# A change to a kernel

A Trainium2 kernel in raw Bass. Each change is traced through the code before it is run; then its result is given, and at the end why.

## The inputs

From the reference program:

~~~python
D_MODEL = 1024
BATCH = 1
SEQ = 128
DEPTH = 2
DEC_BATCH = 1
DEC_SEQ = 256
PAST_LEN = 128
GRID_W = 64
HEAD_DIM = 64
D_ATT = D_MODEL // 2
D_CMLP = D_MODEL // 4
D_CONV = D_MODEL - D_ATT - D_CMLP
D_MIX = D_ATT + D_CMLP + D_CONV
H_ATT = D_ATT // HEAD_DIM
H_CMLP = D_CMLP // HEAD_DIM
CHUNK = 128
CONV_W = 3
NA_KH = 8
NA_KW = 16
NA_QB = 16
NA_KB = 32
D_IN = 3 * D_ATT + 2 * D_CMLP + 3 * D_CONV
D_FF = 2816
N_EXPERTS = 8
TOP_K = 2
N_MOD = 6
EPS = 1e-6
NEG_INF = -1e30
N_DENSE = (DEPTH + 1) // 2
N_MOE = DEPTH // 2
kernel_name = "hybrid_natten_gmlp_shortconv_dit_step"
_drawn_inputs = setup_inputs
def setup_inputs(seed: int = 0) -> dict:
    key = jax.random.key(seed)
    ks = jax.random.split(key, 24)
    nrm = lambda k, shape, s: jax.random.normal(k, shape, jnp.float32) * s
    cache_shape = (DEC_BATCH, DEPTH, PAST_LEN, H_ATT, HEAD_DIM)
    return {
        'x_prompt': nrm(ks[0], (BATCH, SEQ, D_MODEL), 1.0),
        'x_sample': nrm(ks[1], (DEC_BATCH, DEC_SEQ, D_MODEL), 1.0),
        'cache_k': nrm(ks[2], cache_shape, 1.0),
        'cache_v': nrm(ks[3], cache_shape, 1.0),
        'c': nrm(ks[4], (DEC_BATCH, D_MODEL), 1.0),
        'c_ctx': nrm(ks[5], (D_MODEL,), 1.0),
        'w_ada': nrm(ks[6], (DEPTH, D_MODEL, N_MOD * D_MODEL), 0.5 * D_MODEL ** -0.5),
        'b_ada': nrm(ks[7], (DEPTH, N_MOD * D_MODEL), 0.01),
        'norm_g': 1.0 + nrm(ks[8], (DEPTH, 4, D_MODEL), 0.01),
        'w_in': nrm(ks[9], (DEPTH, D_MODEL, D_IN), D_MODEL ** -0.5),
        'w_out': nrm(ks[10], (DEPTH, D_MIX, D_MODEL), D_MIX ** -0.5),
        'rpb': nrm(ks[11], (DEPTH, H_ATT, 2 * NA_KH - 1, 2 * NA_KW - 1), 0.1),
        'g_v': 1.0 + nrm(ks[12], (DEPTH, D_CMLP), 0.01),
        'w_s': nrm(ks[13], (DEPTH, H_CMLP, CHUNK, CHUNK), CHUNK ** -0.5),
        'b_s': 1.0 + nrm(ks[14], (DEPTH, H_CMLP, CHUNK), 0.01),
        'w_conv': nrm(ks[15], (DEPTH, D_CONV, CONV_W), CONV_W ** -0.5),
        'w_ffn_gu': nrm(ks[16], (N_DENSE, D_MODEL, 2 * D_FF), D_MODEL ** -0.5),
        'w_ffn_d': nrm(ks[17], (N_DENSE, D_FF, D_MODEL), D_FF ** -0.5),
        'w_router': nrm(ks[18], (N_MOE, D_MODEL, N_EXPERTS), D_MODEL ** -0.5),
        'w_moe_gu': nrm(ks[19], (N_MOE, N_EXPERTS, D_MODEL, 2 * D_FF), D_MODEL ** -0.5),
        'w_moe_d': nrm(ks[20], (N_MOE, N_EXPERTS, D_FF, D_MODEL), D_FF ** -0.5),
    }
def setup_inputs(seed=0):
    import zlib
    import numpy as np
    out = dict(_drawn_inputs(seed))
    spreads = {}
    factors = {'rpb': 200.0,
     'g_v': 141.561,
     'b_s': 200.0,
     'cache_k': 8.0,
     'cache_v': 5.527,
     'norm_g': 2.875}
    for name, (base, spread) in spreads.items():
        noise = np.random.default_rng([zlib.crc32(name.encode()), seed]).standard_normal(out[name].shape)
        drawn = base * np.exp(spread * noise) if base else spread * noise
        out[name] = __import__('jax').numpy.asarray(drawn.astype(out[name].dtype))
    for name, factor in factors.items():
        out[name] = (out[name] * factor).astype(out[name].dtype)
    return out
~~~

## The kernel

This version passes the check below. Parts that the changes do not touch are left out, as marked.

~~~python
from contextlib import ExitStack
import concourse.bass as bass
from concourse import mybir
F32 = mybir.dt.float32
F32R = mybir.dt.float32r
I32 = mybir.dt.int32
U32 = mybir.dt.uint32
ALU = mybir.AluOpType
ACT = mybir.ActivationFunctionType
AX_X = mybir.AxisListType.X
P = 128
NT = 3
D = 1024
KT = D // P
DEPTH = 2
HD = 64
NH = 8
D_ATT, D_CM, D_CV = 512, 256, 256
D_IN = 3 * D_ATT + 2 * D_CM + 3 * D_CV
OQ, OK, OV = 0, D_ATT, 2 * D_ATT
OU = 3 * D_ATT
OVM = OU + D_CM
OB = OVM + D_CM
OC = OB + D_CV
OH = OC + D_CV
D_FF = 2816
FK = D_FF // P
NE = 8
N_MOD = 6
EPS = 1e-6
NEG = -1e30
GW = 64
KH, KW = 8, 16
NDR = 6
ROWS = 4
SCALE = HD ** -0.5
CHUNK = 2048
RAW = 3
SPL = 3
ADA_B = N_MOD * D // 512
WIN_B = 6
N_ADA, N_WIN, N_WOUT = 2 * ADA_B, 11, 4
GU_B = D_FF // 256
N_GU, N_WD = 2 * GU_B, FK // 2
N_FFN = N_GU + N_WD
ADA_SEQ = [0, 1, 2, 3, 4, 5, 10, 11, 6, 7, 8, 9]
HEAD = 4
ADA_IN_WIN = {w: HEAD + w - 1 for w in range(1, 1 + ADA_B - HEAD)}
ADA_IN_WD = {2 * i + 1: i for i in range(HEAD)}
# ... lines 50 to 63 left out
STREAM = stream()
PLACE = {c: n for n, c in enumerate(STREAM)}
EXP0 = len(STREAM)
assert EXP0 % RAW == 0 and N_FFN % RAW == 0
def turned(i):
    return sum(b // 2 not in (2, 5) for b in ADA_SEQ[:i + 1])
def mix_col(kt):
    return [OQ, OQ + 128, OQ + 256, OQ + 384, OU, OU + 128, OB, OB + 128][kt]
def build(nc, x_prompt, x_sample, cache_k, cache_v, c, c_ctx, w_ada, b_ada, norm_g, w_in, w_out, rpb,
          g_v, w_s, b_s, w_conv, w_ffn_gu, w_ffn_d, w_router, w_moe_gu, w_moe_d,
          y_prompt, y_sample, new_k, new_v, x_park, rpb_pad):
    with ExitStack() as ctx:
        ctx.enter_context(nc.allow_non_contiguous_dma(reason="a few small vectors go to columns"))
        def sb(name, shape, dt=F32):
            return ctx.enter_context(nc.sbuf_tensor(name, shape, dt))
        def sem(name):
            return ctx.enter_context(nc.semaphore(name))
# ... lines 81 to 107 left out
        def at(name, off, shape, dt=F32):
            n = 4
            for s in shape[1:]:
                n *= s
            end[0] = max(end[0], arena + off + n)
            assert arena + off + n <= nc.sbuf_usable_end, (name, arena + off + n, nc.sbuf_usable_end)
            return nc.alloc_sbuf_tensor_at(name, shape, dt, offset=arena + off)
        hf = at("hf", 0, [P, KT, NT * P])
        pr = at("pr", 0, [P, NT, D_IN])
        qT = at("qT", 33792, [P, 4, NT * P])
# ... lines 118 to 125 left out
        cS = at("cS", 70656, [P, KT, P], F32R)
        ws = at("ws", 68608, [P, 4, P])
        wsT = at("wsT", 68608, [P, 4, P])
        gvb = at("gvb", 64512, [P, D_CM])
        wcb = at("wcb", 71680, [P, D_CV, 3])
        bs = at("bs", 74752, [P, 4])
        gate_m = at("gate_m", 74784, [P, D])
        shift = at("shift", 78912, [P, 4, P])
        win_mask = at("win_mask", 80960, [P, GW])
        hhi = at("hhi", 0, [P, FK, NT * P], F32R)
        hlo = at("hlo", 33792, [P, FK, NT * P], F32R)
        pg = at("pg", 67584, [P, NT, 256])
        perm = at("perm", 70656, [P, NT, NT * P])
        yhi = at("yhi", 0, [P, NT, D], F32R)
        ylo = at("ylo", 12288, [P, NT, D], F32R)
        permT = at("permT", 76928, [P, NT, NT * P], F32R)
        wr = at("wr", 33792, [P, KT, NE])
        lg = at("lg", 34048, [P, NT, NE])
        m8 = at("m8", 34144, [P, NT, NE])
        ix = at("ix", 34240, [P, NT, NE], U32)
        ixf = at("ixf", 34336, [P, NT, NE])
        hot = at("hot", 34432, [P, NT, NE])
        ge = at("ge", 34528, [P, NT, 4])
        hot1 = at("hot1", 34624, [P, NT, NE])
        rt = at("rt", 75264, [P, NE + 1, 3, NT])
        cnt = at("cnt", 75616, [P, NE])
        ntile = at("ntile", 75648, [P, NE + 1], I32)
        cur = at("cur", 75712, [P, 3, NT])
        gate_e = at("gate_e", 75776, [P, NT])
        ones = at("ones", 75904, [P, P])
        before = at("before", 76416, [P, P])
        pad = at("pad", 60416, [P, 127])
        ps = ctx.enter_context(nc.psum_tensor("ps", [P, 8, 512], F32))
# ... lines 159 to 180 left out
        s_xn = sem("s_xn")
        s_tr = sem("s_tr")
        s_hf = sem("s_hf")
        s_xhi = sem("s_xhi")
        s_xlo = sem("s_xlo")
# ... lines 186 to 225 left out
        s_back = sem("s_back")
        s_wr = sem("s_wr")
        s_bt = sem("s_bt")
        s_btc = sem("s_btc")
        s_lg = sem("s_lg")
        s_rt = sem("s_rt")
        s_rte = sem("s_rte")
        s_hot = sem("s_hot")
        s_cur = sem("s_cur")
        s_gte = sem("s_gte")
        s_tri = sem("s_tri")
        s_pos = sem("s_pos")
        s_nt = sem("s_nt")
        s_perm = sem("s_perm")
        s_ga = sem("s_ga")
        s_ghi = sem("s_ghi")
        s_glo = sem("s_glo")
        s_yhi = sem("s_yhi")
        s_ylo = sem("s_ylo")
        s_pmt = sem("s_pmt")
        s_pmc = sem("s_pmc")
        s_scm = sem("s_scm")
        s_acc = sem("s_acc")
        s_out = sem("s_out")
        N_CONST = 11
        SPLITS_IN_GATHER = {2: 1, 5: 2}
        GATHER_BANK = [6, 7, 0, 1, 2, 3, 4, 5]
        UNITS = [(t, h) for t in range(NT) for h in range(0, NH, 2)]
        NU = len(UNITS)
        def chunk_src(n):
            def rows(w, k):
                w = w.rearrange("(k p) n -> p k n", p=P)
                return [w[:, 0:k // 2, :], w[:, k // 2:k, :]], k
            kind, l, j = STREAM[n]
            b, h = divmod(j, 2)
            if kind == "ada":
                b = ADA_SEQ[b]
                return rows(w_ada[l, 512 * h:512 * h + 512, 512 * b:512 * b + 512], 4)
            if kind == "win":
                if b == 5:
                    return rows(w_in[l, :, 2560:2816], 8)
# ... lines 267 to 270 left out
        def ada_stage(l, i):
            return f if l and i < HEAD else stage
        def ffn_src(gu, dn, j):
            if j < N_GU:
                b, h = divmod(j, 2)
                v = gu.rearrange("(k p) n -> p k n", p=P)
                return [v[:, 4 * h:4 * h + 4, o + 256 * b:o + 256 * b + 256] for o in (0, D_FF)], 0
            q = j - N_GU
            v = dn.rearrange("(k p) n -> p k n", p=P)
            return [v[:, 2 * q:2 * q + 1, :], v[:, 2 * q + 1:2 * q + 2, :]], 2
        def raw_parts(i, k):
            if k == 0:
                v = raw[i][:, :].rearrange("p (k n) -> p k n", k=4)
                return [v[:, :, 0:256], v[:, :, 256:512]]
            v = raw[i][:, :].rearrange("p (k n) -> p k n", k=k)
            return [v[:, 0:k // 2, :], v[:, k // 2:k, :]]
        class Chain:
            def __init__(self, eng, s):
                self.eng, self.s, self.n = eng, s, 0
            def __call__(self, ins):
                self.n += 1
                ins.then_inc(self.s, 1)
                self.eng.wait_ge(self.s, self.n)
        def by_tiles(eng, T, part, e, none=None):
            with eng.If(T < 2):
                if none is not None:
                    with eng.If(T > 0):
                        part(1, e)
                    with eng.Else():
                        none()
                else:
                    part(1, e)
            with eng.Else():
                with eng.If(T < 3):
                    part(2, e)
                with eng.Else():
                    part(3, e)
        block = ctx.enter_context(nc.Block())
        @block.sync
        def _(sp):
            def load(n):
                if n >= RAW:
                    sp.wait_ge(s_lo, n - RAW + 1)
                src, k = chunk_src(n)
                for to, of in zip(raw_parts(n % RAW, k), src):
                    sp.dma_start(to, of).then_inc(s_raw[n % RAW], 16)
            sp.dma_start(sil[:, :, 0], c_ctx.rearrange("(k p) -> p k", p=P)).then_inc(s_c, 16)
# ... lines 318 to 321 left out
            sp.dma_start(x[:, 1:3, :], x_sample[0].rearrange("(t p) d -> p t d", p=P)).then_inc(s_x, 16)
            for n in range(RAW, EXP0):
                load(n)
            with sp.Fori(0, NE) as e:
                gu = w_moe_gu[0, bass.ds(e, 1), :, :].rearrange("e k n -> (e k) n")
                dn = w_moe_d[0, bass.ds(e, 1), :, :].rearrange("e k n -> (e k) n")
                for j in range(N_FFN):
                    sp.wait_ge(s_lo, e * N_FFN + (EXP0 + j - RAW + 1))
                    src, k = ffn_src(gu, dn, j)
                    for to, of in zip(raw_parts(j % RAW, k), src):
                        sp.dma_start(to, of).then_inc(s_raw[j % RAW], 16)
        @block.gpsimd
        def _(pool):
# ... lines 335 to 339 left out
            def clear_brow(l, i):
                chain(pool.memset(ada_stage(l, i)[:, 2, :], 0.0))
            def brow(l, i):
                if i >= 2:
                    pool.wait_ge(s_modr, ADA_B * l + i - 1)
                o = b_ada[l, 512 * ADA_SEQ[i]:512 * ADA_SEQ[i] + 512].offset
                pool.dma_start(ada_stage(l, i)[0:33:32, 2, 512 * (i % 2):512 * (i % 2) + 512],
                               bass.AP(b_ada.tensor, o, [[0, 2], [1, 512]])).then_inc(s_brow[i % 2], 16)
            def norm_row(l, j):
                pool.dma_start(stage[:, 1, :], bass.AP(norm_g.tensor, norm_g[l, j, :].offset, [[0, P], [1, D]])
                               ).then_inc(s_gb, 16)
# ... lines 351 to 378 left out
            for l in range(DEPTH):
                if l:
                    pool.wait_ge(s_tr, 2 * KT)
                    clear_brow(l, 0)
                    brow(l, 0)
# ... lines 384 to 421 left out
            pool.dma_start(x_park.rearrange("(t p) d -> p t d", p=P), x[:, :, :]).then_inc(s_park, 16)
            pool.dma_start(wr[:, :, :], w_router[0].rearrange("(k p) e -> p k e", p=P)).then_inc(s_wr, 16)
            chain(pool.memset(ones[:, :], 1.0))
            chain(pool.memset(before[:, :], 1.0))
# ... lines 426 to 431 left out
        def _(act):
            chain = Chain(act, s_ac)
            state = {"n": 0}
            def split(n, j=None):
                s = (n if j is None else j) % SPL
                if j is None:
                    act.wait_ge(s_raw[s], 32 * (n // RAW + 1))
                    if n >= SPL:
                        act.wait_ge(s_pe, n - SPL + 1)
                else:
                    e = n
                    act.wait_ge(s_raw[s], e * (32 * N_FFN // RAW) + 32 * ((EXP0 + j) // RAW + 1))
                    act.wait_ge(s_pe, e * N_FFN + (EXP0 + j - SPL + 1))
                act.activation(whi[s][:, :], raw[s][:, :], ACT.Copy).then_inc(s_hi, 1)
            def upto(n):
                while state["n"] <= min(n, EXP0 + 2):
                    split(state["n"])
                    state["n"] += 1
            def rms(r, t, src, junk, width):
                act.activation(junk, src, ACT.Square, accum_out=ss[:, r, t:t + 1]).then_inc(s_ss, 1)
                act.wait_ge(s_ss, NT * r + t + 1)
                act.activation(rs[:, r, t:t + 1], ss[:, r, t:t + 1], ACT.Sqrt, bias=eps[:, 0:1], scale=1.0 / width
                               ).then_inc(s_sq, 1)
            def norm(s, l, half, n_next):
                r = 5 * l + 3 * half
                flat = hf[:, :, :].rearrange("p a n -> p (a n)")
                if s == 0:
                    act.wait_ge(s_x, 32)
                    act.wait_ge(s_const, N_CONST)
                for t in range(NT):
                    if s:
                        act.wait_ge(s_xr, NT * (s - 1) + t + 1)
                    rms(r, t, x[:, t, :], flat[:, D * t:D * t + D], D)
                upto(n_next)
                act.wait_ge(s_modc, 2 * l + half + 1)
                for kt in range(KT):
                    act.wait_ge(s_tr, KT * s + kt + 1)
                    p6 = ps[:, 6 + kt % 2, :]
                    sh, sc = modc[:, 2 * half, kt, :], modc[:, 2 * half + 1, kt, :]
                    act.activation(hf[:, kt, 0:P], p6[:, 0:P], ACT.Identity, bias=sh[:, 0:1], scale=sc[:, 0:1])
                    ins = act.activation(hf[:, kt, P:3 * P], p6[:, P:3 * P], ACT.Identity,
                                         bias=sh[:, 1:2], scale=sc[:, 1:2])
                    ins.then_inc(s_hf, 1)
            def residual(s, l, half):
                r = 5 * l + 2 + 2 * half
                flat = hf[:, :, :].rearrange("p a n -> p (a n)")
                for t in range(NT):
                    if s == 3:
                        act.wait_ge(s_acc, NT * NE + NT)
                        src = f[:, t, :]
                    else:
                        if t < NT - 1:
                            act.wait_ge(s_y, 2 * s + t + 1)
                        else:
                            last = ("wout", l, N_WOUT - 1) if half == 0 else ("ffn", 0, N_FFN - 1)
                            act.wait_ge(s_pe, PLACE[last] + 1)
                        src = ps[:, 2 * t:2 * t + 2, :].rearrange("p a n -> p (a n)")
                    rms(r, t, src, flat[:, D * t:D * t + D], D)
            def gates(s):
                for i in range(4):
                    act.wait_ge(s_gt, 4 * s + i + 1)
                    act.activation(f[:, i // 2, 512 * (i % 2):512 * (i % 2) + 512], ps[:, 6 + i % 2, :], ACT.Copy
                                   ).then_inc(s_gtc, 1)
            act.wait_ge(s_c, 32)
            chain(act.activation(sil[:, :, :], sil[:, :, :], ACT.Silu))
            act.activation(silh[:, :, :], sil[:, :, :], ACT.Copy).then_inc(s_sil, 1)
            def ahead(j, e):
                if e is None:
                    upto(PLACE["ffn", 0, j])
                else:
                    while state["j"] <= j:
                        split(e, state["j"])
                        state["j"] += 1
            def gate_up(T, k, e=None):
                state["j"] = 3
                def hi(b):
                    for i in range(2):
                        act.wait_ge(s_ht, k * 2 * GU_B + 2 * b + i + 1)
                        act.activation(hhi[:, 2 * b + i, 0:P * T], ps[:, 6 + i, 0:P * T], ACT.Copy
                                       ).then_inc(s_hhi, 1)
                for b in range(GU_B):
                    ahead(2 * b + 3, e)
                    if e is None:
                        act.wait_ge(s_pe, PLACE["ffn", 0, 2 * b + 1] + 1)
                    else:
                        act.wait_ge(s_pe, e * N_FFN + (EXP0 + 2 * b + 2))
                    if b:
                        act.wait_ge(s_ht, k * 2 * GU_B + 2 * b)
                    for t in range(T):
                        ins = act.activation(pg[:, t, :], ps[:, 2 * t + b % 2, 0:256], ACT.Silu)
                    ins.then_inc(s_sg, 1)
                    if b:
                        hi(b - 1)
                ahead(N_GU + 2, e)
                hi(GU_B - 1)
            def gather(T, e, splits=()):
                for kt in range(KT):
                    if kt in splits:
                        split(e, splits[kt])
                    act.wait_ge(s_ga, e * KT + kt + 1)
                    act.activation(xhi[:, kt, 0:P * T], ps[:, GATHER_BANK[kt], 0:P * T], ACT.Copy
                                   ).then_inc(s_ghi, 1)
            def gather_next(T, e):
                gather(T, e, SPLITS_IN_GATHER)
            def expert(T, e):
                for t in range(T):
# ... lines 538 to 544 left out
                with act.If(e < NE - 1):
                    split(e + 1, 0)
                act.wait_ge(s_pe, e * N_FFN + (EXP0 + N_FFN))
                for t in range(T):
                    ins = act.activation(yhi[:, t, :], ps[:, 2 * t:2 * t + 2, :].rearrange("p a n -> p (a n)"),
                                         ACT.Copy)
                ins.then_inc(s_yhi, 1)
            upto(2 * HEAD - 3)
            for l in range(DEPTH):
                norm(2 * l, l, 0, PLACE["win", l, 0] + 1)
                for b in range(WIN_B):
                    n = PLACE["win", l, min(2 * b + 1, N_WIN - 1)]
                    upto(n + 2)
                    w = 512 if b < 5 else 256
                    for t in range(NT):
# ... lines 560 to 571 left out
                    if b == 3:
# ... lines 573 to 576 left out
                        for t in range(NT):
                            rms(5 * l + 1, t, pr[:, t, OVM:OVM + D_CM], f[:, t, 0:D_CM], D_CM)
                for i in range(0, 9, 2):
                    act.wait_ge(s_qk, 9 * l + i + 1)
# ... lines 581 to 585 left out
                def exp(u):
                    w = P if UNITS[u][0] == 0 else NT * P
                    s = u % 4
                    act.wait_ge(s_sm, NU * l + u + 1)
                    if u >= 4:
                        act.wait_ge(s_o, NU * l + u - 3)
                    for a in range(2):
                        ins = act.activation(pS[:, s, a, 0:w], pS[:, s, a, 0:w], ACT.Exp, bias=nm[:, s, 1, a:a + 1],
                                             accum_out=den[:, s, a:a + 1])
                    ins.then_inc(s_ex, 1)
                def pt_copy(u):
                    w = P if UNITS[u][0] == 0 else NT * P
                    act.wait_ge(s_pt, NU * l + u + 1)
                    if u >= 2:
                        act.wait_ge(s_pv, NU * l + u - 1)
                    act.activation(pT[:, u % 2, :, 0:w], ps[:, 4:6, 0:w], ACT.Copy).then_inc(s_ptc, 1)
# ... lines 602 to 607 left out
                    act.wait_ge(s_mt, KT * l + kt + 1)
                    act.activation(xhi[:, kt, :], ps[:, 6 + kt % 2, 0:384], ACT.Copy).then_inc(s_mhi, 1)
                n = PLACE["wout", l, N_WOUT - 1] + 2
                upto(n - 1)
                gates(2 * l)
                upto(n)
                act.wait_ge(s_kv, 32 * (l + 1))
                residual(2 * l, l, 0)
                norm(2 * l + 1, l, 1, n)
                if l == 0:
                    gate_up(NT, 0)
                    ahead(N_FFN - 1, None)
                    gates(1)
                    upto(PLACE["win", 1, 0] + 1)
                    residual(1, 0, 1)
            act.wait_ge(s_park, 16)
            for i in range(6):
                act.wait_ge(s_bt, i + 1)
                t, h = divmod(i, 2)
                act.activation(x[:, t, 512 * h:512 * h + 512], ps[:, 6 + i % 2, :], ACT.Copy).then_inc(s_btc, 1)
            act.wait_ge(s_rt, 1)
            act.activation(ge[:, :, 1], ge[:, :, 0], ACT.Exp).then_inc(s_rte, 1)
            upto(EXP0 + 2)
            act.wait_ge(s_nt, 1)
            T0 = act.value_load(ntile[0:1, 0:1], min_val=0, max_val=3)
            by_tiles(act, T0, gather, 0)
            with act.Fori(0, NE) as e:
                T = act.value_load(ntile[0:1, bass.ds(e, 1)], min_val=0, max_val=3)
                next_T = act.value_load(ntile[0:1, bass.ds(e + 1, 1)], min_val=0, max_val=3)
                by_tiles(act, T, expert, e)
                by_tiles(act, next_T, gather_next, e + 1, lambda: None)
            residual(3, 1, 1)
            for t in range(NT):
                act.wait_ge(s_xr, 9 + t + 1)
                out = y_prompt[0] if t == 0 else y_sample[0, P * (t - 1):P * t, :]
                act.dma_start(out, x[:, t, :]).then_inc(s_out, 16)
            act.wait_ge(s_out, 48)
        @block.vector
        def _(dve):
            chain = Chain(dve, s_dv)
            state = {"n": 0}
            def split(n, j=None):
                s = (n if j is None else j) % SPL
                if j is None:
                    dve.wait_ge(s_hi, n + 1)
                else:
                    dve.wait_ge(s_hi, n * N_FFN + (EXP0 + j + 1))
                dve.tensor_tensor(wlo[s][:, :], raw[s][:, :], whi[s][:, :].bitcast(F32), ALU.subtract
                                  ).then_inc(s_lo, 1)
            def upto(n):
                while state["n"] <= min(n, EXP0 + 2):
                    split(state["n"])
                    state["n"] += 1
            def inverse_rms(r, t):
                dve.wait_ge(s_sq, NT * r + t + 1)
                chain(dve.reciprocal(rs[:, r, t:t + 1], rs[:, r, t:t + 1]))
            def build_cs():
                for i in range(4):
                    src = silh[:, :, :].bitcast(F32) if i < 2 else sill[:, :, :]
                    g = i % 2
                    ins = dve.tensor_copy(cS[:, :, 32 * i:32 * i + 32], src[:, :, g:g + 1].to_broadcast([P, KT, 32]))
                ins.then_inc(s_cs, 1)
            def ada(l, i):
                n = PLACE["ada", l, 2 * i + 1]
                upto(n + 2)
                dve.wait_ge(s_pe, n + 1)
                dve.wait_ge(s_brow[i % 2], 16 * (ADA_B // 2 * l + i // 2 + 1))
# ... lines 675 to 687 left out
            def mod_columns(l, half):
                dve.wait_ge(s_colmm, turned(ADA_B) * l + HEAD * (half + 1))
                dve.wait_ge(s_gcol, 16 * 2 * DEPTH)
                m = 2 * half
                src = [ps[:, 7, 16 * i:16 * i + 16].rearrange("p (k g) -> p k g", g=2) for i in (m, m + 1)]
                dve.tensor_copy(modc[:, m, :, :], src[0])
                for g in range(2):
                    ins = dve.scalar_tensor_tensor(out=modc[:, m + 1, :, g], in0=src[1][:, :, g], scalar=1.0,
                                                   in1=gcol[:, l, half, :], op0=ALU.add, op1=ALU.mult)
                ins.then_inc(s_modc, 1)
            def norm(s, l, half):
# ... lines 699 to 704 left out
                for kt in range(KT if s < 3 else 0):
                    dve.wait_ge(s_hf, KT * s + kt + 1)
                    dve.tensor_copy(xhi[:, kt, :], hf[:, kt, :]).then_inc(s_xhi, 1)
                    dve.wait_ge(s_xhi, KT * s + kt + 1)
                    dve.tensor_tensor(xlo[:, kt, :], hf[:, kt, :], xhi[:, kt, :].bitcast(F32), ALU.subtract
                                      ).then_inc(s_xlo, 1)
            def residual(s, l, half):
                r = 5 * l + 2 + 2 * half
                for t in range(NT):
                    g = min(t, 1)
                    inverse_rms(r, t)
                    if s == 3:
                        dve.wait_ge(s_gt, 12 + g + 1)
                        dve.wait_ge(s_back, 16)
                        y, z1 = f[:, t, :], f[:, t, :]
                        gate = ps[:, 2 * g:2 * g + 2, :].rearrange("p a n -> p (a n)")
                    else:
                        dve.wait_ge(s_gtc, 4 * s + 4)
                        y, z1 = ps[:, 2 * t:2 * t + 2, :].rearrange("p a n -> p (a n)"), f[:, 2, :]
                        gate = f[:, g, :]
                    chain(dve.scalar_tensor_tensor(out=z1, in0=y, scalar=rs[:, r, t:t + 1], in1=gate,
                                                   op0=ALU.mult, op1=ALU.mult))
                    dve.tensor_tensor(x[:, t, :], x[:, t, :], z1, ALU.add).then_inc(s_xr, 1)
            dve.wait_ge(s_sil, 1)
            chain(dve.tensor_tensor(sill[:, :, :], sil[:, :, :], silh[:, :, :].bitcast(F32), ALU.subtract))
            def ahead(j, e):
                if e is None:
                    upto(PLACE["ffn", 0, j])
                else:
                    while state["j"] <= j:
                        split(e, state["j"])
                        state["j"] += 1
            def choose(e):
                dve.tensor_copy(cur[:, :, :], rt[:, e, :, :] if isinstance(e, int) else
                                rt[:, bass.ds(e, 1), :, :].rearrange("p e i t -> p (e i) t")).then_inc(s_cur, 1)
                dve.wait_ge(s_cur, e + 1)
                for t in range(NT):
                    ins = dve.tensor_scalar(perm[:, t, :], iota[:, :], cur[:, 1, t:t + 1],
                                            cur[:, 2, t:t + 1], ALU.is_equal, ALU.mult)
                ins.then_inc(s_perm, 1)
            def gate_up(T, k, e=None):
                state["j"] = 3
                def lo(b):
                    for i in range(2):
                        dve.wait_ge(s_hhi, k * 2 * GU_B + 2 * b + i + 1)
                        dve.tensor_tensor(hlo[:, 2 * b + i, 0:P * T], ps[:, 6 + i, 0:P * T],
                                          hhi[:, 2 * b + i, 0:P * T].bitcast(F32), ALU.subtract).then_inc(s_hlo, 1)
                for b in range(GU_B):
                    ahead(2 * b + 3, e)
                    dve.wait_ge(s_sg, k * GU_B + b + 1)
                    for t in range(T):
                        ins = dve.tensor_tensor(pg[:, t, :], pg[:, t, :], ps[:, 2 * t + b % 2, 256:512], ALU.mult)
                    ins.then_inc(s_pm, 1)
                    if b:
                        lo(b - 1)
                    if e is not None and b == 3:
                        dve.wait_ge(s_pmt, e * NT + NT)
                        choose(e + 1)
                ahead(N_GU + 2, e)
                lo(GU_B - 1)
            def gather(T, e, splits=()):
                for kt in range(KT):
                    if kt in splits:
                        split(e, splits[kt])
                    dve.wait_ge(s_ghi, e * KT + kt + 1)
                    dve.tensor_tensor(xlo[:, kt, 0:P * T], ps[:, GATHER_BANK[kt], 0:P * T],
                                      xhi[:, kt, 0:P * T].bitcast(F32), ALU.subtract).then_inc(s_glo, 1)
            def gather_next(T, e):
                gather(T, e, SPLITS_IN_GATHER)
            def expert(T, e):
                gate_up(T, e + 1, e)
                ahead(N_FFN - 1, e)
                with dve.If(e < NE - 1):
                    split(e + 1, 0)
                dve.wait_ge(s_yhi, e + 1)
                for t in range(T):
                    ins = dve.tensor_tensor(ylo[:, t, :], ps[:, 2 * t:2 * t + 2, :].rearrange("p a n -> p (a n)"),
                                            yhi[:, t, :].bitcast(F32), ALU.subtract)
                ins.then_inc(s_ylo, 1)
# ... lines 784 to 786 left out
            for l in range(DEPTH):
                upto(PLACE["win", l, 0] + 1)
                norm(2 * l, l, 0)
                for i in range(HEAD, ADA_B):
# ... lines 791 to 798 left out
                ins.then_inc(s_vn, 1)
                upto(PLACE["win", l, N_WIN - 1] + 2)
                dve.wait_ge(s_ld[l][0], 16 * 2 * NH)
                dve.wait_ge(s_const, N_CONST)
# ... lines 803 to 825 left out
                def tap(j):
                    return wcb[:, :, j].rearrange("p (a c) -> p a c", a=1).to_broadcast([P, NT, D_CV])
# ... lines 828 to 855 left out
                def out(u):
                    t, h = UNITS[u]
                    s = u % 4
                    dve.wait_ge(s_pv, NU * l + u + 1)
                    chain(dve.reciprocal(rden[:, s, :], den[:, s, :]))
                    dve.tensor_tensor(pr[:, t, 64 * h:64 * h + 128].rearrange("p (a d) -> p a d", a=2),
                                      ps[:, 6 + u % 2, 0:128].rearrange("p (a d) -> p a d", a=2),
                                      rden[:, s, :].rearrange("p (a d) -> p a d", d=1).to_broadcast([P, 2, HD]),
                                      ALU.mult).then_inc(s_o, 1)
# ... lines 865 to 869 left out
                for kt in range(KT):
                    dve.wait_ge(s_mhi, KT * l + kt + 1)
                    dve.tensor_tensor(xlo[:, kt, :], ps[:, 6 + kt % 2, 0:384], xhi[:, kt, :].bitcast(F32),
                                      ALU.subtract).then_inc(s_mlo, 1)
                upto(PLACE["wout", l, N_WOUT - 1] + 2)
                residual(2 * l, l, 0)
                norm(2 * l + 1, l, 1)
                if l == 0:
                    dve.wait_ge(s_cvd, 1)
                    build_cs()
                    gate_up(NT, 0)
                    for j in range(N_GU, N_FFN):
                        ahead(j, None)
                        if j - N_GU in ADA_IN_WD:
                            ada(1, ADA_IN_WD[j - N_GU])
                        if j - N_GU == max(ADA_IN_WD):
                            mod_columns(1, 0)
                    upto(PLACE["win", 1, 0] + 1)
                    residual(1, 0, 1)
            dve.wait_ge(s_lg, 1)
            chain(dve.tensor_copy(lg[:, :, :], ps[:, 0:NT, 0:NE]))
            for t in range(NT):
                ins = dve.max(m8[:, t, :], lg[:, t, :])
            chain(ins)
            dve.tensor_tensor(ge[:, :, 0], m8[:, :, 1], m8[:, :, 0], ALU.subtract).then_inc(s_rt, 1)
            for t in range(NT):
                ins = dve.max_index(ix[:, t, :], m8[:, t, :], lg[:, t, :])
            chain(ins)
            chain(dve.tensor_copy(ixf[:, :, :], ix[:, :, :]))
            places = iota[:, 0:NE].rearrange("p (a e) -> p a e", a=1).to_broadcast([P, NT, NE])
            by_expert = rt[:, 0:NE, :, :].rearrange("p e i t -> p i t e")
            chain(dve.tensor_tensor(hot[:, :, :], places, ixf[:, :, 0:1].to_broadcast([P, NT, NE]), ALU.is_equal))
            chain(dve.tensor_tensor(hot1[:, :, :], places, ixf[:, :, 1:2].to_broadcast([P, NT, NE]), ALU.is_equal))
            chain(dve.memset(rt[:, NE, :, :], 0.0))
            dve.tensor_tensor(by_expert[:, 2], hot[:, :, :], hot1[:, :, :], ALU.add).then_inc(s_hot, 1)
            dve.wait_ge(s_rte, 1)
            chain(dve.tensor_scalar(ge[:, :, 2], ge[:, :, 1], 1.0, None, ALU.add))
            chain(dve.reciprocal(ge[:, :, 2], ge[:, :, 2]))
            chain(dve.tensor_tensor(ge[:, :, 3], ge[:, :, 1], ge[:, :, 2], ALU.mult))
            chain(dve.tensor_tensor(hot[:, :, :], hot[:, :, :], ge[:, :, 2:3].to_broadcast([P, NT, NE]), ALU.mult))
            chain(dve.tensor_tensor(hot1[:, :, :], hot1[:, :, :], ge[:, :, 3:4].to_broadcast([P, NT, NE]), ALU.mult))
            chain(dve.tensor_tensor(by_expert[:, 0], hot[:, :, :], hot1[:, :, :], ALU.add))
            dve.wait_ge(s_pos, 1)
            chain(dve.tensor_copy(by_expert[:, 1], ps[:, 0:NT, 64:64 + NE]))
            chain(dve.memset(ntile[:, :], 0))
            chain(dve.tensor_scalar(cnt[:, :], ps[:, 3, 0:NE], float(P), None, ALU.is_gt))
            chain(dve.tensor_scalar(lg[:, 0, :], ps[:, 3, 0:NE], float(2 * P), 1.0, ALU.is_gt, ALU.add))
            dve.tensor_tensor(ntile[:, 0:NE], cnt[:, :], lg[:, 0, :], ALU.add).then_inc(s_nt, 1)
            choose(0)
            for t in range(NT):
                dve.memset(f[:, t, :], 0.0).then_inc(s_acc, 1)
            upto(EXP0 + 2)
            dve.wait_ge(s_nt, 1)
            T0 = dve.value_load(ntile[0:1, 0:1], min_val=0, max_val=3)
            by_tiles(dve, T0, gather, 0)
            with dve.Fori(0, NE) as e:
                T = dve.value_load(ntile[0:1, bass.ds(e, 1)], min_val=0, max_val=3)
                next_T = dve.value_load(ntile[0:1, bass.ds(e + 1, 1)], min_val=0, max_val=3)
                by_tiles(dve, T, expert, e)
                by_tiles(dve, next_T, gather_next, e + 1, lambda: dve.sem_inc(s_glo, KT))
                dve.tensor_copy(gate_e[:, :], rt[:, bass.ds(e, 1), 0, :].rearrange("p e t -> p (e t)")
                                ).then_inc(s_gte, 1)
                dve.wait_ge(s_gte, e + 1)
                for t in range(NT):
                    dve.wait_ge(s_scm, e * NT + t + 1)
                    dve.scalar_tensor_tensor(out=f[:, t, :], in0=ps[:, 2 * t:2 * t + 2, :].rearrange("p a n -> p (a n)"),
                                             scalar=gate_e[:, t:t + 1], in1=f[:, t, :], op0=ALU.mult, op1=ALU.add
                                             ).then_inc(s_acc, 1)
            residual(3, 1, 1)
        @block.tensor
        def _(pe):
            def pe_done(ins):
                ins.then_inc(s_pe, 1)
            def three(out, a_hi, a_lo, w_hi, w_lo, start, stop):
                pe.matmul(out, a_hi, w_hi, start=start, stop=False)
                pe.matmul(out, a_hi, w_lo, start=False, stop=False)
                return pe.matmul(out, a_lo, w_hi, start=False, stop=stop)
            def halves(n, k):
                return (whi[n % SPL][:, :].rearrange("p (k n) -> p k n", k=k),
                        wlo[n % SPL][:, :].rearrange("p (k n) -> p k n", k=k))
            def ada_turn(l, i):
                mod, h = divmod(ADA_SEQ[i], 2)
                if mod in (2, 5):
                    return
                m = [0, 1, None, 2, 3][mod]
                pe.wait_ge(s_modr, ADA_B * l + i + 1)
                for j in range(4):
                    o = 16 * m + 2 * (4 * h + j)
                    a = 512 * (i % 2) + P * j
                    ins = pe.matmul(ps[:, 7, o:o + 2], ada_stage(l, i)[:, 0, a:a + P], sel[:, :],
                                    start=True, stop=True)
                ins.then_inc(s_colmm, 1)
# ... lines 962 to 979 left out
            def norm(s):
                for kt in range(KT):
                    if kt == 1 and s % 2 == 0:
                        pe.wait_ge(s_modc, s + 1)
                    if kt >= 2:
                        pe.wait_ge(s_hf, KT * s + kt - 1)
                    for t in range(NT):
                        if kt == 0:
                            pe.wait_ge(s_xn, NT * s + t + 1)
                        ins = pe.transpose(ps[:, 6 + kt % 2, P * t:P * t + P], f[:, t, P * kt:P * kt + P], ident[:, :])
                    ins.then_inc(s_tr, 1)
            def win(l):
                for b in range(WIN_B):
# ... lines 993 to 1074 left out
                def turn(u):
                    pe.wait_ge(s_ex, NU * l + u + 1)
                    if u >= 1:
                        pe.wait_ge(s_ptc, NU * l + u)
                    for a in range(2):
                        for j in range(1 if UNITS[u][0] == 0 else NT):
                            ins = pe.transpose(ps[:, 4 + a, P * j:P * j + P], pS[:, u % 4, a, P * j:P * j + P],
                                               ident[:, :])
                    ins.then_inc(s_pt, 1)
# ... lines 1084 to 1130 left out
            def wout(l):
                def wait(q):
                    pe.wait_ge(s_lo, PLACE["wout", l, q] + 1)
                    pe.wait_ge(s_mlo, KT * l + 2 * q + 2)
                def between(q):
                    if q == 2:
                        pe.wait_ge(s_mlo, KT * (l + 1))
                        gates(2 * l, gate_m)
                down(NT, xhi, xlo, lambda q: PLACE["wout", l, q], KT, wait, s_y, between)
            def gates(s, gate):
                for i in range(4):
                    if i >= 2:
                        pe.wait_ge(s_gtc, 4 * s + i - 1)
                    ins = pe.matmul(ps[:, 6 + i % 2, :], selb[:, i // 2, :],
                                    gate[:, 512 * (i % 2):512 * (i % 2) + 512], start=True, stop=True)
                    ins.then_inc(s_gt, 1)
            def last_gates():
                pe.wait_ge(s_acc, NT * NE + NT)
                for g in range(2):
                    for h in range(2):
                        ins = pe.matmul(ps[:, 2 * g + h, :], selb[:, g, :], gate_f[:, 512 * h:512 * h + 512],
                                        start=True, stop=True)
                    ins.then_inc(s_gt, 1)
            def turn(T, k, b):
                pe.wait_ge(s_pm, k * GU_B + b + 1)
                for i in range(2):
                    if b:
                        pe.wait_ge(s_hlo, k * 2 * GU_B + 2 * (b - 1) + i + 1)
                    for t in range(T):
                        ins = pe.transpose(ps[:, 6 + i, P * t:P * t + P], pg[:, t, P * i:P * i + P], ident[:, :])
                    ins.then_inc(s_ht, 1)
            def gate_up(T, k, e=None):
                def wait_lo(j):
                    if e is None:
                        pe.wait_ge(s_lo, PLACE["ffn", 0, j] + 1)
                    else:
                        pe.wait_ge(s_lo, e * N_FFN + (EXP0 + j + 1))
                def place(j):
                    return PLACE["ffn", 0, j] if e is None else j
                for b in range(GU_B):
                    if b >= 2:
                        pe.wait_ge(s_pm, k * GU_B + b - 1)
                    if b == 1 and e is not None:
                        pe.wait_ge(s_pmc, e * NT + NT)
                        if T < NT:
                            pe.sem_inc(s_pmt, NT - T)
                    for h in range(2):
                        wait_lo(2 * b + h)
                        hi, lo = halves(place(2 * b + h), 4)
                        for t in range(T):
                            if e is not None and b == 0 and h == 0:
                                pe.wait_ge(s_acc, e * NT + t + 1)
                            for kk in range(4):
                                kt = 4 * h + kk
                                ins = three(ps[:, 2 * t + b % 2, :], xhi[:, kt, P * t:P * t + P],
                                            xlo[:, kt, P * t:P * t + P], hi[:, kk, :], lo[:, kk, :],
                                            kt == 0, kt == KT - 1)
                        pe_done(ins)
                    if b:
                        turn(T, k, b - 1)
            def project(T, k, e=None):
                def wait(q):
                    if e is None:
                        pe.wait_ge(s_lo, PLACE["ffn", 0, N_GU + q] + 1)
                    else:
                        pe.wait_ge(s_lo, e * N_FFN + (EXP0 + N_GU + q + 1))
                    pe.wait_ge(s_hlo, k * 2 * GU_B + 2 * q + 2)
                def between(q):
                    if q == 0:
                        turn(T, k, GU_B - 1)
                    if e is None and q in ADA_IN_WD:
                        if q == min(ADA_IN_WD):
                            pe.wait_ge(s_hlo, 2 * GU_B)
                        ada(1, ADA_IN_WD[q])
                    if e is None and q == max(ADA_IN_WD) + 1:
                        pe.wait_ge(s_modc, 3)
                        gates(1, gate_f)
                def even_banks():
                    pe.wait_ge(s_pm, (k + 1) * GU_B)
                if e is None:
                    down(T, hhi, hlo, lambda q: PLACE["ffn", 0, N_GU + q], FK, wait, s_y, between,
                         even_banks)
                else:
                    down(T, hhi, hlo, lambda q: N_GU + q, FK, wait, None, between, even_banks)
            def gather(T, e):
                pe.wait_ge(s_perm, e + 1)
                pe.wait_ge(s_hlo, e * 2 * GU_B + 2 * GU_B)
                for kt in range(KT):
                    if kt == 2 and not isinstance(e, int):
                        pe.wait_ge(s_ylo, e)
                    for t in range(NT):
                        ins = pe.matmul(ps[:, GATHER_BANK[kt], 0:P * T], x[:, t, P * kt:P * kt + P], perm[:, t, 0:P * T],
                                        start=(t == 0), stop=(t == NT - 1))
                    ins.then_inc(s_ga, 1)
            def expert(T, e):
                pe.wait_ge(s_glo, e * KT + KT)
                for t in range(T):
                    if t >= 2:
                        pe.wait_ge(s_pmc, e * NT + 1)
                    for i in range(NT):
                        ins = pe.transpose(ps[:, 6 + t % 2, P * i:P * i + P], perm[:, i, P * t:P * t + P], ident[:, :])
                    ins.then_inc(s_pmt, 1)
                gate_up(T, e + 1, e)
                project(T, e + 1, e)
            def scatter(T, e):
                pe.wait_ge(s_acc, e * NT + NT)
                pe.wait_ge(s_ylo, e + 1)
                for i in range(NT):
                    pe.wait_ge(s_glo, e * KT + (KT + 2 * i + 4))
                    for h in range(2):
                        for t in range(T):
                            a, o = permT[:, t, P * i:P * i + P], slice(512 * h, 512 * h + 512)
                            pe.matmul(ps[:, 2 * i + h, :], a, yhi[:, t, o], start=(t == 0), stop=False)
                            ins = pe.matmul(ps[:, 2 * i + h, :], a, ylo[:, t, o], start=False, stop=(t == T - 1))
                    ins.then_inc(s_scm, 1)
            pe.wait_ge(s_const, N_CONST)
            for i in range(HEAD):
                ada(0, i)
            for l in range(DEPTH):
                norm(2 * l)
                win(l)
                mixer(l)
                wout(l)
                norm(2 * l + 1)
                if l == 0:
                    pe.wait_ge(s_xlo, KT * 2)
                    gate_up(NT, 0)
                    project(NT, 0)
            for i in range(6):
                t, h = divmod(i, 2)
                pe.wait_ge(s_hf, KT * 4)
                if i >= 2:
                    pe.wait_ge(s_btc, i - 1)
                for j in range(4):
                    ins = pe.transpose(ps[:, 6 + i % 2, P * j:P * j + P], hf[:, 4 * h + j, P * t:P * t + P], ident[:, :])
                ins.then_inc(s_bt, 1)
            pe.wait_ge(s_wr, 16)
            for t in range(NT):
                for kt in range(KT):
                    ins = pe.matmul(ps[:, t, 0:NE], hf[:, kt, P * t:P * t + P], wr[:, kt, :],
                                    start=(kt == 0), stop=(kt == KT - 1))
            ins.then_inc(s_lg, 1)
            pe.wait_ge(s_hot, 1)
            pe.wait_ge(s_tri, 1)
            for t in range(NT):
                for i in range(t + 1):
                    pe.matmul(ps[:, t, 64:64 + NE], ones[:, :] if i < t else before[:, :], rt[:, 0:NE, 2, i],
                              start=(i == 0), stop=(i == t))
            for t in range(NT):
                ins = pe.matmul(ps[:, 3, 0:NE], ones[:, :], rt[:, 0:NE, 2, t], start=(t == 0), stop=(t == NT - 1))
            ins.then_inc(s_pos, 1)
            pe.wait_ge(s_btc, 6)
            pe.wait_ge(s_nt, 1)
            T0 = pe.value_load(ntile[0:1, 0:1], min_val=0, max_val=3)
            by_tiles(pe, T0, gather, 0)
            with pe.Fori(0, NE) as e:
                T = pe.value_load(ntile[0:1, bass.ds(e, 1)], min_val=0, max_val=3)
# ... lines 1288 to 1292 left out
_INS = ['x_prompt', 'x_sample', 'cache_k', 'cache_v', 'c', 'c_ctx', 'w_ada', 'b_ada', 'norm_g', 'w_in', 'w_out',
        'rpb', 'g_v', 'w_s', 'b_s', 'w_conv', 'w_ffn_gu', 'w_ffn_d', 'w_router', 'w_moe_gu', 'w_moe_d']
_OUTS = [(1, P, D), (1, 2 * P, D), (1, DEPTH, P, NH, HD), (1, DEPTH, P, NH, HD)]
def kernel(**inputs):
# ... lines 1297 to 1301 left out
    for name in _INS:
        a = _np.ascontiguousarray(inputs[name])
        arrays[f"in_{name}_dram"] = a
        args.append(nc.dram_tensor(f"in_{name}_dram", a.shape, mybir.dt.from_np(a.dtype), kind="ExternalInput").ap())
    for i, shape in enumerate(_OUTS):
        args.append(nc.dram_tensor(f"out_{i}_dram", shape, F32, kind="ExternalOutput").ap())
    args.append(nc.dram_tensor("x_park", (NT * P, D), F32, kind="Internal").ap())
    args.append(nc.dram_tensor("rpb_pad", (DEPTH, 7 * NH, GW, 127), F32, kind="Internal").ap())
# ... lines 1310 to 1313 left out
~~~

## The check

Each version is built for the chip and then run in the instruction-level simulator with its race detector on. The run must end, and the outputs must be finite and agree with the reference within bounds. A version can fail by a data race, a semaphore race, a deadlock, NaN or inf, wrong values, a read of memory that it has not written, or a refusal by the build. The simulator fills memory that was never written with NaN and refuses most reads of bytes that still belong to an earlier tile.

## Change 1, to the kernel above

~~~diff
--- before.py
+++ after.py
@@ -248,7 +248,7 @@
         s_acc = sem("s_acc")
         s_out = sem("s_out")
         N_CONST = 11
-        SPLITS_IN_GATHER = {2: 1, 5: 2}
+        SPLITS_IN_GATHER = {1: 1, 3: 2}
         GATHER_BANK = [6, 7, 0, 1, 2, 3, 4, 5]
         UNITS = [(t, h) for t in range(NT) for h in range(0, NH, 2)]
         NU = len(UNITS)
@@ -477,7 +477,7 @@
                 flat = hf[:, :, :].rearrange("p a n -> p (a n)")
                 for t in range(NT):
                     if s == 3:
-                        act.wait_ge(s_acc, NT * NE + NT)
+                        act.wait_ge(s_acc, NT * NE + t + 1)
                         src = f[:, t, :]
                     else:
                         if t < NT - 1:
@@ -620,13 +620,13 @@
                     gates(1)
                     upto(PLACE["win", 1, 0] + 1)
                     residual(1, 0, 1)
+            act.wait_ge(s_rt, 1)
+            act.activation(ge[:, :, 1], ge[:, :, 0], ACT.Exp).then_inc(s_rte, 1)
             act.wait_ge(s_park, 16)
             for i in range(6):
                 act.wait_ge(s_bt, i + 1)
                 t, h = divmod(i, 2)
                 act.activation(x[:, t, 512 * h:512 * h + 512], ps[:, 6 + i % 2, :], ACT.Copy).then_inc(s_btc, 1)
-            act.wait_ge(s_rt, 1)
-            act.activation(ge[:, :, 1], ge[:, :, 0], ACT.Exp).then_inc(s_rte, 1)
             upto(EXP0 + 2)
             act.wait_ge(s_nt, 1)
             T0 = act.value_load(ntile[0:1, 0:1], min_val=0, max_val=3)
@@ -886,6 +886,9 @@
                             mod_columns(1, 0)
                     upto(PLACE["win", 1, 0] + 1)
                     residual(1, 0, 1)
+            dve.wait_ge(s_tr, 4 * KT)
+            for t in range(NT):
+                dve.memset(f[:, t, :], 0.0).then_inc(s_acc, 1)
             dve.wait_ge(s_lg, 1)
             chain(dve.tensor_copy(lg[:, :, :], ps[:, 0:NT, 0:NE]))
             for t in range(NT):
@@ -909,6 +912,7 @@
             chain(dve.tensor_tensor(hot[:, :, :], hot[:, :, :], ge[:, :, 2:3].to_broadcast([P, NT, NE]), ALU.mult))
             chain(dve.tensor_tensor(hot1[:, :, :], hot1[:, :, :], ge[:, :, 3:4].to_broadcast([P, NT, NE]), ALU.mult))
             chain(dve.tensor_tensor(by_expert[:, 0], hot[:, :, :], hot1[:, :, :], ALU.add))
+            upto(EXP0 + 2)
             dve.wait_ge(s_pos, 1)
             chain(dve.tensor_copy(by_expert[:, 1], ps[:, 0:NT, 64:64 + NE]))
             chain(dve.memset(ntile[:, :], 0))
@@ -916,9 +920,6 @@
             chain(dve.tensor_scalar(lg[:, 0, :], ps[:, 3, 0:NE], float(2 * P), 1.0, ALU.is_gt, ALU.add))
             dve.tensor_tensor(ntile[:, 0:NE], cnt[:, :], lg[:, 0, :], ALU.add).then_inc(s_nt, 1)
             choose(0)
-            for t in range(NT):
-                dve.memset(f[:, t, :], 0.0).then_inc(s_acc, 1)
-            upto(EXP0 + 2)
             dve.wait_ge(s_nt, 1)
             T0 = dve.value_load(ntile[0:1, 0:1], min_val=0, max_val=3)
             by_tiles(dve, T0, gather, 0)
@@ -1256,20 +1257,20 @@
                     pe.wait_ge(s_xlo, KT * 2)
                     gate_up(NT, 0)
                     project(NT, 0)
+            pe.wait_ge(s_wr, 16)
+            pe.wait_ge(s_hf, KT * 4)
+            for t in range(NT):
+                for kt in range(KT):
+                    ins = pe.matmul(ps[:, t, 0:NE], hf[:, kt, P * t:P * t + P], wr[:, kt, :],
+                                    start=(kt == 0), stop=(kt == KT - 1))
+            ins.then_inc(s_lg, 1)
             for i in range(6):
                 t, h = divmod(i, 2)
-                pe.wait_ge(s_hf, KT * 4)
                 if i >= 2:
                     pe.wait_ge(s_btc, i - 1)
                 for j in range(4):
                     ins = pe.transpose(ps[:, 6 + i % 2, P * j:P * j + P], hf[:, 4 * h + j, P * t:P * t + P], ident[:, :])
                 ins.then_inc(s_bt, 1)
-            pe.wait_ge(s_wr, 16)
-            for t in range(NT):
-                for kt in range(KT):
-                    ins = pe.matmul(ps[:, t, 0:NE], hf[:, kt, P * t:P * t + P], wr[:, kt, :],
-                                    start=(kt == 0), stop=(kt == KT - 1))
-            ins.then_inc(s_lg, 1)
             pe.wait_ge(s_hot, 1)
             pe.wait_ge(s_tri, 1)
             for t in range(NT):
~~~

### Trace

1. The diff, hunk by hunk:
 - `SPLITS_IN_GATHER`: splits of chunks 1 and 2 move to kt 1 and 3 (raw, whi, wlo; s_hi, s_lo).
 - ACT `residual`, s == 3: the wait drops from `NT * NE + NT` (27) to `NT * NE + t + 1` (25, 26, 27).
 - ACT tail: the s_rt wait and the `Exp` on ge go before the six copies into x.
 - DVE: a new `wait_ge(s_tr, 4 * KT)`, and the f memsets with their three s_acc increments go before s_lg.
 - DVE: `upto(EXP0 + 2)` goes before the s_pos wait.
 - PE: router matmuls into banks 0, 1, 2 go before the six transposes into banks 6 and 7; one s_hf wait now leads both.

2. Splits: can ACT or DVE stick? For e+1, j=1, ACT waits for s_pe at (e+1)*N_FFN + EXP0 - 1, and for j=2 at (e+1)*N_FFN + EXP0. `expert` on ACT has already waited for e*N_FFN + EXP0 + N_FFN, the same number as the larger. The sp load of j=2 needs s_lo at (e+1)*N_FFN + EXP0, which expert e's own splits supply. Both engines use the same dictionary, so the s_hi order matches. The weight slots are free and nothing here blocks.

3. Router first on PE: is any bank still in use? Banks 0 to 5 were read by residual(2). s_hf at 32 means that ACT finished norm(3), whose `act.wait_ge(s_xr, NT * (s - 1) + t + 1)` reaches 9, after all three DVE residual tiles. wr is covered by s_wr. Banks 0 to 2 are free.

4. Is there a cycle among the moved waits? PE increments s_lg before any s_btc wait. DVE then copies lg and increments s_rt; ACT runs `Exp`, then waits for s_bt. PE issues transposes 0 and 1 freely, and transpose 2 waits for s_btc 1, which ACT supplies. DVE's `hot` needs nothing from ACT, and s_rte comes before the copies. DVE's early `upto` needs s_hi from ACT's `upto(EXP0 + 2)`, which needs only the six copies, s_raw and s_pe. PE's s_pos needs s_hot, already incremented by DVE. This ends without a cycle.

5. Early f memset: does anyone still read f? The PE transposes of norm(3) read f; s_tr reaches 32 at the last of them, and DVE waits for that. The previous DVE writes to f feed those transposes. s_acc becomes 3 earlier, so does a bank guard weaken? For e=0 PE enters gate_up after `pe.wait_ge(s_glo, e * KT + KT)`, which follows all DVE reads in the routing phase and gather. The banks remain covered.

6. ACT residual, values: is f[:, t, :] final at 24 + t + 1? Increments run 3 from memsets, then 3 per expert. After expert 6 the count is 24; for e=7, tile 0 gives 25, tile 1 gives 26, tile 2 gives 27. All come from DVE, in order, so src is final for each t.

7. ACT residual, the other operand: what does the squaring write? `rms(r, t, src, flat[:, D * t:D * t + D], D)` puts junk into `hf`, and `hf = at("hf", 0, ...)`. `yhi = at("yhi", 0, [P, NT, D], F32R)` sits at the same offset. Each is 12288 bytes per partition, so `flat[:, 0:1024]` is exactly the bytes of `yhi[:, 0, :]`.

8. Who still reads yhi when s_acc is 25? In `scatter`, for i = 0, 1, 2 and each t in range(T), PE runs `pe.matmul(ps[:, 2 * i + h, :], a, yhi[:, t, o], ...)`, and s_scm rises once per i. DVE's increment to 25 waits for `s_scm >= e * NT + t + 1` = 22, meaning only i = 0 of expert 7 is done. The i = 1 and i = 2 matmuls, with t = 0, still read yhi[:, 0, :]. T is at least 1, since ntile is a 0/1 flag times a factor for nonzero flags or a sum, as checked next.

9. The line is `ALU.add` of cnt (0 or 1) and lg (1 or 2), so ntile is 1 to 3 and yhi tile 0 is always read.

10. Does anything else hold ACT back? After `expert` for e=7 the next T is the cleared ntile entry NE, 0, and ACT's `none` is an empty lambda. Its waits were for s_pe and earlier counts, all before the scatter. The old value 27 implied s_scm 24, which ordered every scatter matmul before the junk write; the new 25 leaves i = 1 and 2 unordered. At t=1, count 26 still leaves i = 2 open, touching yhi[:, 1, :] if T is 2 or more.

11. Weighing: the splits, the reorderings and the f memset close. The ACT junk write over yhi[:, 0, :] has no order with the PE reads for i = 1 and 2 of the last expert, on every schedule, and a race detector should report it. Wrong values are only a possible consequence of the same fault. Parts of mixer, norm and down are left out and do not bear on this. The forecast is a data race in SBUF.

Verdict before the run: it fails with a data race (chance of passing: 4 in 100).

### Result

The version read memory that it had not written, or went out of bounds.

~~~text
RuntimeError: Attempt to read data for sbuf tensor yhi_73 (id: 59) accessed memory that's potentially conflicting with
  - hf_49 (line 114, 
~~~

## Trying a fix

Steps 7 and 8 found this fault. The message, cut after line 114, names `yhi_73` as the tensor being read and `hf_49` as the one in conflict: the junk squares lie over `yhi`. A repair must again order every scatter matmul before the first junk write, which count 27 does.

~~~diff
--- before.py
+++ after.py
@@ -478,5 +478,5 @@
                 for t in range(NT):
                     if s == 3:
-                        act.wait_ge(s_acc, NT * NE + t + 1)
+                        act.wait_ge(s_acc, NT * NE + NT)
                         src = f[:, t, :]
                     else:
~~~

Count 27 needs `s_scm` at 24, so the i = 2 matmuls of expert 7 have finished before the first square goes into `hf`. The other hunks stay. What may still show is a second fault that the early stop hid, in the moved splits, the router matmuls ahead of the transposes, or the early memset of `f`; steps 2 to 5 found those ordered. The wait itself is that of the passing kernel and adds no cycle. Chance of passing: 88 in 100.

The patched version passed the check.

The run confirms that with count 27 back the kernel passes, with no second fault showing; it was not run on a chip. The patch cures the fault. It gives up one part of the change, the early release of the squares for tiles 0 and 1. A repair need not order every scatter matmul before the first square, as was said above: the squares could go elsewhere. `ylo` ends at 24576 and `hhi` at 33792, so the squares of tiles 0 and 1, 4096 bytes each, would fit between them, while a third would run into `hlo`. Lines 118 to 125, which may place further tiles there, are left out. No run tested the other hunks one by one.

## Why change 1 failed

The rule that decides the case comes from the check's text: most reads are refused where their bytes hold another tile's data. The missing order comes from the code. Before the change one count guarded both the source `f` and the scratch bytes of the squares; the per-tile count is enough for `f` alone.

A chip would be exposed too: the engines are independent and only semaphores order them, so the scatter could multiply squares. Not run there.

The trace in hindsight. Steps 7, 8 and 10 reached the cause, and the patched version bears them out. Step 11 named the wrong report. It said "a race detector should report it" without asking which check meets the pair first. When ACT's write comes before the remaining PE reads, the ownership refusal stops the run at the read. The code left the order open, so a race report was possible, but the refusal should have been weighed against it.

Step 8 also described ntile muddily as a "0/1 flag times a factor"; step 9's sum, 0 or 1 plus 1 or 2, is the right reading. The trace named no second fault, and the patched version's run showed none.

To carry over. When a wait is loosened to a per-tile count, check the instruction's scratch output as well as its source: list the tiles laid over those bytes and their last readers. If the overwritten bytes are later read under another tile's name, weigh the ownership refusal as well as a race report.
